# A change to a kernel

A Trainium2 kernel in raw Bass. Each change is traced through the code before it is run; then its result is given, and at the end why.

## The inputs

From the reference program:

~~~python
D_MODEL = 1024
BATCH = 1
SEQ = 512
DEPTH = 2
N_MIXERS = 2
N_REC_LAYERS = (DEPTH + 1) // 2
N_ATT_LAYERS = DEPTH // 2
EPS = 1e-6
D_RNN = D_MODEL
RG_BLOCKS = 4
RG_BW = D_RNN // RG_BLOCKS
CONV_W = 4
RG_C = 8.0
H_ATT = 16
D_QK = 64
D_V = 64
D_LAT = 128
H_IDX = 8
D_IDX = 64
TOPK_MAX = 256
Q_BLOCK = 128
ATT_SCALE = D_QK ** -0.5
IDX_W_SCALE = (H_IDX ** -0.5) * (D_IDX ** -0.5)
ATT_IN_SPLITS = [H_ATT * D_QK,
                 H_ATT * D_QK + D_LAT,
                 H_ATT * D_QK + D_LAT + H_IDX * D_IDX,
                 H_ATT * D_QK + D_LAT + H_IDX * D_IDX + D_IDX]
ATT_IN_DIM = ATT_IN_SPLITS[-1] + H_IDX
NUM_BUCKETS = 32
MAX_DISTANCE = 128
MAX_EXACT = NUM_BUCKETS // 2
D_FF = 4 * D_MODEL
DEPTH_2 = 1
GLA_HEADS = 4
GLA_KEY_DIM = D_MODEL // 2
GLA_VALUE_DIM = D_MODEL
GLA_HEAD_K = GLA_KEY_DIM // GLA_HEADS
GLA_HEAD_V = GLA_VALUE_DIM // GLA_HEADS
GATE_RANK = 16
GATE_NORMALIZER = 16.0
CHUNK = 64
POOL_GROUPS = 4
POOL_WIDTH = D_MODEL // 2
def setup_inputs(seed=0):
    out = dict(first_inputs(seed))
    for name, value in second_inputs(seed + 1).items():
        if name != "x":
            out[name + "_2"] = value
    return out
def setup_inputs(seed=0):
    import zlib
    import numpy as np
    out = dict(_drawn_inputs(seed))
    spreads = {}
    factors = {'rec_b_a': 8.0,
     'rec_b_x': 8.0,
     'att_kv_norm_g': 8.0,
     'rel_bias': 2.812,
     'b_decay_fwd_2': 4.916,
     'b_decay_bwd_2': 4.915,
     'gla_norm_2': 3.555,
     'pool_scale_2': 2.723,
     'norm_ffn_2': 2.672}
    for name, (base, spread) in spreads.items():
        noise = np.random.default_rng([zlib.crc32(name.encode()), seed]).standard_normal(out[name].shape)
        drawn = base * np.exp(spread * noise) if base else spread * noise
        out[name] = __import__('jax').numpy.asarray(drawn.astype(out[name].dtype))
    for name, factor in factors.items():
        out[name] = (out[name] * factor).astype(out[name].dtype)
    return out
~~~

## The kernel

This version passes the check below. Parts that the changes do not touch are left out, as marked.

~~~python
import concourse.bass as bass
from concourse import mybir
from contextlib import ExitStack
import numpy as np
F = mybir.dt.float32
R = mybir.dt.float32r
BF = mybir.dt.bfloat16
U32 = mybir.dt.uint32
ALU = mybir.AluOpType
ACT = mybir.ActivationFunctionType
KB = 1024
S = 512
FG = [(0, 8), (8, 8), (16, 6)]
class Ring:
    def __init__(self, banks, filled, emptied):
        self.banks, self.filled, self.emptied, self.slot = banks, filled, emptied, {}
    def add(self, *labels):
        for label in labels:
            assert label not in self.slot, label
            self.slot[label] = len(self.slot)
# ... lines 21 to 23 left out
    def bank(self, label):
        return self.banks[self.place(label)[0]]
# ... lines 26 to 36 left out
    def take(self, label):
        return self.emptied[self.place(label)[0]], 1
class Steps:
    def __init__(self, sem):
        self.sem, self.n = sem, 0
# ... lines 42 to 57 left out
def program(nc, I, out, scratch):
    ctx = ExitStack()
    def sem(name):
        return ctx.enter_context(nc.semaphore(name))
    base = (nc.sbuf_base + 255) // 256 * 256
    count = [0]
    def at(name, offset, shape, dt=F):
# ... lines 65 to 68 left out
        return nc.alloc_sbuf_tensor_at(f"{name}_{count[0]}", shape, dt, offset=base + offset)
# ... lines 70 to 90 left out
    def pool(name, kb, shape, dt=F):
        return at(name, o_pool + kb * KB, shape, dt)
# ... lines 93 to 113 left out
    ring = Ring(banks[:6], [sem(f"s_full{i}") for i in range(6)], [sem(f"s_free{i}") for i in range(6)])
# ... lines 115 to 153 left out
    ain, wo = I["att_w_in"][0, :, :], I["att_w_o"][0, :, :]
# ... lines 155 to 178 left out
    panels(("wo",), wo, 0, 1024)
# ... lines 180 to 217 left out
            if g < 3:
                blocks(("up", l, g + 1), 8)
            blocks(("dn", l, g), 8)
    ring.add(("x", 0, 0), ("x", 0, 1), "v0", *[("x", j, g) for j in range(1, 4) for g in range(2)], "v1", ("xr", 0), ("xr", 1), ("xr", 2),
             "root_x", ("xr", 3), "v2", *[("xr", m) for m in range(4, 8)])
    for m in range(4):
        u_end["xr", m] = ("xr", 2 * m + 1)
    for n in range(4):
        ring.add(*[("ga", n, g, j) for g in range(2) for j in range(2)])
        u_end["ga", n // 2 * 2] = ("ga", n, 1, 1)
    blocks(("gate",), 8)
    blocks(("ro",), 8)
    ring_mlp(0)
    pair("ckw", "c", "kw")
    ring.add("root_a")
    ring.add(("qi", 0), ("qi", 1), "wit", "cn", *dot_groups[0])
    u_end["qi", 0] = ("qi", 1)
    pair(("qi", 1), ("qi", 2), ("qi", 3))
    ring.add(*dot_groups[1], ("gv", 0), ("gv", 1))
    for m in range(8):
        if m < 6:
            ring.add(*dot_groups[m + 2])
        ring.add(("q", m))
        u_end["q", m // 2] = ("q", m)
# ... lines 242 to 254 stand in the diff
    ring_mlp(1)
    pair("lr", "lr")
    pair(("Q", 0), ("qk", 0), ("qk", 2))
    ring.add("ss", "ss2")
    pair(("K", 0), ("qk", 1), ("qk", 3))
    ring.add("rt", ("z", 0, 0), ("z", 0, 1))
    pair(("V", 0), ("v", 0, 0), ("v", 0, 1))
    pair(("V", 1), ("v", 1, 0), ("v", 1, 1))
    for h in range(4):
        ring.add(("sc", h, 0), ("sc", h, 1), ("kt", h, 0), ("kt", h, 1))
        if h == 0:
            pair(("Q", 1), ("qk", 4), ("qk", 6))
        else:
            ring.add(("on", h - 1, 0), ("on", h - 1, 1))
            pair(("R", h), ("r", 2 * h), ("r", 2 * h + 1))
        between = ("R", 0) if h == 0 else ("GA", h - 1)
        for g in range(2):
            ring.add(*[("kv", h, g, d, par) for d in range(2) for par in range(2)])
            ring.add(("r", g) if h == 0 else ("gz", 2 * (h - 1) + g))
        u_end[between] = ("r", 1) if h == 0 else ("gz", 2 * (h - 1) + 1)
        if h < 3:
            ring.add(("z", h + 1, 0), ("z", h + 1, 1))
        if h == 0:
            pair(("K", 1), ("qk", 5), ("qk", 7))
        elif h < 3:
# ... lines 280 to 303 left out
    blocks(("fd", 2), 7)
    ring.add(*[("y", 0, j) for j in range(4)], ("fd", 2, 7), *[("y", 1, j) for j in range(4)], "rt2")
    u_end["fd", 2, 3] = ("fd", 2, 7)
    ends = [u_end[label] for label, u in sorted(u_of.items(), key=lambda x: x[1])]
    s_v0, s_v1, s_v2, s_xin = sem("s_v0"), sem("s_v1"), sem("s_v2"), [sem(f"s_xin{b}") for b in range(4)]
    s_const = sem("s_const")
    CONST = {name: i + 1 for i, name in enumerate(["ident0", "identb0", "ones", "onesc", "eps", "ident", "identb",
                                                   "maskf0", "maskb0", "maskf1", "masks", "maskb1", "maskb2"])}
    s_ahi, s_alo = sem("s_ahi"), sem("s_alo")
    FILL = {"rec": 0, "mlp0": 8, "att": 16, "mlp1": 24, "gla": 32, "ffn": 40}
    s_sq = sem("s_sq")
    SQ = {"mlp0": 0, "att": 8, "mlp1": 16, "ffn": 24, "out": 32}
    s_rstd = sem("s_rstd")
    RSTD = {"mlp0": 1, "att": 2, "mlp1": 3, "gla": 4, "ffn": 5}
    s_dve, s_act = sem("s_dve_steps"), sem("s_act_steps")
    s_ssq, s_ssd, s_diag, s_vec = sem("s_ssq"), sem("s_ssd"), sem("s_diag"), sem("s_vec")
    s_xc, s_xch, s_xcl, s_spl, s_spl2 = sem("s_xc"), sem("s_xch"), sem("s_xcl"), sem("s_spl"), sem("s_spl2")
    s_v, s_dec, s_a2, s_w1, s_r, s_ux, s_scan = (sem(n) for n in ("s_v", "s_dec", "s_a2", "s_w1", "s_r", "s_ux", "s_scan"))
    s_gelu, s_tap = sem("s_gelu"), sem("s_tap")
    s_mix, s_yh, s_yl = sem("s_mix"), sem("s_yh"), sem("s_yl")
    s_q, s_hhi, s_hlo = sem("s_q"), sem("s_hhi"), sem("s_hlo")
    s_uk, s_uv, s_sc, s_oh, s_kk = (sem(n) for n in ("s_uk", "s_uv", "s_sc", "s_oh", "s_kk"))
    s_g = [sem(f"s_g{i}") for i in range(2)]
    s_kkd, s_csq, s_c = (sem(n) for n in ("s_kkd", "s_csq", "s_c"))
# ... lines 328 to 334 stand in the diff
    s_std, s_var, s_x2, s_sz = sem("s_std"), sem("s_var"), sem("s_x2"), sem("s_sz")
    s_abs, s_ln, s_cum, s_ex, s_ke, s_qe, s_xl, s_exl, s_kd = (sem(n) for n in (
        "s_abs", "s_ln", "s_cum", "s_ex", "s_ke", "s_qe", "s_xl", "s_exl", "s_kd"))
    s_st, s_o, s_osq, s_gno, s_gns, s_on, s_o2h, s_o2l = (sem(n) for n in ("s_st", "s_o", "s_osq", "s_gno", "s_gns", "s_on", "s_o2h", "s_o2l"))
    s_rth, s_sr, s_ta, s_m, s_uz, s_po = (sem(n) for n in ("s_rth", "s_sr", "s_ta", "s_m", "s_uz", "s_po"))
    s_m2, s_mg, s_mgh, s_mgl = (sem(n) for n in ("s_m2", "s_mg", "s_mgh", "s_mgl"))
    s_ft, s_fgate, s_fu = sem("s_ft"), sem("s_fgate"), sem("s_fu")
    s_y, s_rtok, s_sq7, s_yt = sem("s_y"), sem("s_rtok"), sem("s_sq7"), sem("s_yt")
    s_out = [sem(f"s_out{j}") for j in range(4)]
    xtok = pool("xtok", 0, [128, 4, 1024])
    xsq = pool("xsq", 16, [128, 1024])
    diag = pool("diag", 20, [128, 4, 128])
    ssq = pool("ssq", 22, [128, 8])
    xsd = pool("xsd", 24, [128, 1024])
    NT = 94
    sqt, sqa, std, rstd = (pool(n, NT + 2 * i, [128, S]) for i, n in enumerate(("sqt", "sqa", "std", "rstd")))
    gt = [pool("gt", 102 + 2 * i, [128, S]) for i in range(2)]
    XC = pool("XC", 0, [128, 8, S])
    XCh, XCl = pool("XCh", 16, [128, 8, S], R), pool("XCl", 32, [128, 8, S], R)
    G = pool("G", 48, [128, 8, S])
    pads = [pool("pads", 84 + 2.25 * i, [128, 3 + S]) for i in range(3)]
    TR = pool("TR", 64, [128, 8, S])
    U = pool("U", 32, [128, 8, S])
    YSh, YSl = pool("YSh", 16, [128, 8, S], R), pool("YSl", 32, [128, 8, S], R)
    tmp = [pool("tmp", 80 + 2 * i, [128, S]) for i in range(6)]
    Hhi = [pool("Hhi", 32 * i, [128, 8, S], R) for i in range(2)]
    Hlo = [pool("Hlo", 16 + 32 * i, [128, 8, S], R) for i in range(2)]
    ht = [pool("ht", 64 + 2 * i, [128, S]) for i in range(4)]
    hq = [pool("hq", 72 + 2 * i, [128, S]) for i in range(4)]
    KT, VT = at("KT", o_ahi, [128, 8, S]), at("VT", o_alo, [128, 4, 1024])
    OSh, OSl = pool("OSh", 0, [128, 8, S], R), pool("OSl", 16, [128, 8, S], R)
    qi = pool("qi", 32, [128, 4, S])
    kk = pool("kk", 40, [128, S])
    rel = [pool("rel", 42 + 2 * i, [128, S]) for i in range(4)] + [pool("rel", 18 + 2 * i, [128, S]) for i in range(4)]
    w_uk = pool("w_uk", 50, [128, 8, 128])
    GB = pool("GB", 32, [128, 16, S])
    QT = pool("QT", 64, [128, 8, S])
# ... lines 372 to 377 stand in the diff
    wk_off = [0, 128, 384, 768]
    work = pool("work", 84, [128, 1280])
    pen = pool("pen", 89, [128, 1280], BF)
    wiT = pool("wiT", 91.5, [128, S])
    wit = pool("wit", 93.5, [128, 4, 8])
    t8 = pool("t8", 93.625, [128, 3, 8])
    stat = pool("stat", 93.75, [128, 8, 4])
    w_uv = pool("w_uv", 94, [128, 16, 64])
    rb = pool("rb", 58, [32, 16])
    oh = pool("oh", 60, [32, 640])
    gv = pool("gv", 102, [16, 640])
    sqb, sqt2 = gt
    QK = pool("QK", 0, [128, 8, S])
    V = pool("V", 16, [128, 4, 4, 256])
    lr = pool("lr", 32, [96, S])
    CM = pool("CM", 34, [128, 8, 64])
    wdec = pool("wdec", 36, [96, 512])
    SR = pool("SR", 48, [128, 8, S])
    O2h, O2l = pool("O2h", 48, [128, 8, S], R), pool("O2l", 0, [128, 8, S], R)
    t1_, t2_, cum, qe, ke = ([pool(n, 64 + 12 * d + 2 * i, [128, S]) for d in range(2)] for i, n in enumerate(("t1", "t2", "cum", "qe", "ke")))
    sc_t = [pool("sc_t", 74 + 12 * d, [128, 4, 128]) for d in range(2)]
    kdt = [pool("kdt", 72 + 12 * d, [128, 4, 128]) for d in range(2)]
    ST = [pool("ST", 88, [128, 7, 256]), pool("ST", 40, [128, 7, 256])]
    On = pool("On", 96, [128, 4, 256])
# ... lines 402 to 413 left out
    ft = [pool("ft", 80 + 2 * i, [128, S]) for i in range(4)]
    Y = at("Y", o_ahi, [128, 8, S])
    YT = pool("YT", 64, [128, 4, 1024])
    cmv = CM[:, :, :].rearrange("p a c -> p (a c)")
    tiles = [(j, h) for j in range(4) for h in range(16)]
    fcount = {}
    for g in range(3):
        for j in range(FG[g][1]):
            fcount[g, j] = len(fcount)
    state_order = [list(range(7)), list(range(7, 0, -1))]
    def state_pairs(g, d, par):
        ns = (4 * g + par, 4 * g + 2 + par) if d == 0 else (7 - 4 * g - par, 5 - 4 * g - par)
        return [n for n in ns if n in state_order[d]]
    def state_frees(i):
        return i not in (0, 1, 4)
    def state_done(h, d, i):
        if state_frees(i):
            return ring.free(("kv", h, i // 4, d, i % 2))
        return s_st, 6 * h + (2 * d + i + 1 if i < 4 else 5 + d)
    dots = [label[1:] for group in dot_groups for label in group]
    def scored(dot):
        j, h = dot
        if h == 0:
            return s_relw, {1: 1, 2: 2, 3: 3, 0: 11}[j]
# ... lines 438 to 443 stand in the diff
    def whole(u):
        return max(k.stop for k, _, _ in units[u]), max(n.stop for _, n, _ in units[u])
    def sync_program(e):
        def load(u):
            s = u % 2
            if u >= 2:
                e.wait_ge(s_lo[s], u // 2)
            if u == u_of["wo", 2]:
                e.wait_ge(*ring.full(("t", 63)))
            for k, n, src in units[u]:
                e.dma_start(stage[s][:, k, n], src).then_inc(s_w[s], 16)
        xin = I["x"].rearrange("o (b p) n -> p (o b) n", p=128)
        e.dma_start(xtok[:, 0, :], xin[:, 0, :]).then_inc(s_xin[0], 16)
        e.dma_start(rows0[:, :], I["norm_mix_g"].rearrange("l (c p) -> (l c) p", p=128)).then_inc(s_v0, 16)
        e.dma_start(stage[0][:, :, 0:128], units[0][0][2][:, :, 0:128]).then_inc(s_load_a, 16)
        for b in range(1, 4):
            e.dma_start(xtok[:, b, :], xin[:, b, :]).then_inc(s_xin[b], 16)
        e.dma_start(stage[0][:, :, 128:256], units[0][0][2][:, :, 128:256]).then_inc(s_w[0], 16)
        for u in range(1, len(units)):
            load(u)
        oview = out.rearrange("o (b p) n -> p (o b) n", p=128)
        for j in range(4):
            e.wait_ge(s_yt, j + 1)
            e.wait_ge(*ring.free(("y", 1, j)))
# ... lines 468 to 471 left out
    def gpsimd_program(e):
# ... lines 473 to 559 left out
        causal(3, *scored((3, 7)))
        lo(52)
        for h in range(1, 8):
            add_score(0, h)
        causal(0, *scored((0, 7)))
        def bias_load(h0, h1, i):
            src = bass.AP(scratch.tensor, 640 * h0, [[1, 128], [640, h1 - h0], [1, S]])
            e.dma_start(GB[:, h0:h1, :], src).then_inc(s_g[i], 16)
        e.wait_ge(*ring.full(("uk", 1)))
        e.wait_ge(*ring.full(("dot", 0, 7)))
        e.wait_ge(s_sc, 16)
        bias_load(0, 8, 0)
        bias_load(8, 16, 1)
        def penalty(j):
            wsl, psl = work[:, wk_off[j]:wk_off[j] + (j + 1) * 128], pen[:, wk_off[j]:wk_off[j] + (j + 1) * 128]
            if j:
                e.wait_ge(s_found, (j + 1) * 16 - 16)
                e.tensor_scalar(psl, wsl, -3.2e38, -1e30, ALU.is_gt, ALU.mult).then_inc(s_pen[j], 1)
            else:
                e.wait_ge(s_sco[0], 1)
                e.tensor_scalar(psl, wsl, -2.9e38, -1e30, ALU.is_lt, ALU.mult).then_inc(s_pen[j], 1)
        penalty(0)
        penalty(1)
        lo(53)
# ... lines 584 to 589 stand in the diff
        e.wait_ge(s_osl, 8)
        for m in range(8):
            square("mlp1", m, ring.free(("wo", m)))
        relu_squared(1)
        for m in range(1, 8):
            for i, (acc, t) in enumerate(((sqa, sqt), (sqb, sqt2))):
                e.wait_ge(s_tsa, 2 * m + i + 1)
                if m > 1:
                    e.wait_ge(s_tsp, 2 * (m - 2) + i + 1)
                e.tensor_tensor(acc[:, :], acc[:, :], t[:, :], ALU.add).then_inc(s_tsp, 1)
        e.wait_ge(*ring.full(("dn", 1, 3, 7)))
        e.memset(CM[:, :, :], 1.0).then_inc(s_cm, 1)
        e.wait_ge(s_cm, 1)
        e.memset(CM[:, :, 0:1], 0.0).then_inc(s_cm, 1)
        e.memset(wdec[:, :], 0.0).then_inc(s_cm, 1)
        e.wait_ge(s_cm, 3)
        e.dma_start(wdec[0:16, :], I["w_decay_up_fwd_2"][0, :, :]).then_inc(s_wd, 16)
        e.dma_start(wdec[80:96, :], I["w_decay_up_bwd_2"][0, :, :]).then_inc(s_wd, 16)
        def decayed_keys(h):
            e.wait_ge(*ring.free(("qk", 2 * h + 1)))
            for d in range(2):
                e.wait_ge(s_ex, 4 * h + 2 * d + 2)
                e.tensor_tensor(ke[d][:, :], QK[:, 2 * h + 1, :], t2_[d][:, :], ALU.mult).then_inc(s_ke, 1)
        def remaining_keys(h):
# ... lines 614 to 645 left out
    def tensor_program(e):
# ... lines 647 to 776 left out
        def dots_of(group):
            for label in group:
                _, j, h = label
# ... lines 780 to 790 left out
        e.wait_ge(s_oh, 32)
        for i in range(2):
            ps = begin(("gv", i))
            e.matmul(ps[0:16, 0:320], rb[:, :], oh[:, i * 320:(i + 1) * 320], start=True, stop=True).then_inc(*ring.put(("gv", i)))
        for m in range(8):
            if m < 6:
                dots_of(dot_groups[m + 2])
            if m % 2 == 0:
                s = take_unit(("q", m // 2))
            product(("q", m), s, m % 2 * 128, Ahi, Alo)
            if m == 3:
                e.wait_ge(s_uk, 16)
                for i in range(2):
                    transposes(("uk", i), [w_uk[:, 4 * i + c, :] for c in range(4)])
        e.wait_ge(s_c, 1)
        e.wait_ge(*ring.free(("uk", 0)))
        e.wait_ge(*ring.free(("uk", 1)))
        for c in range(8):
            ps = begin(("K", c))
            e.matmul(ps[:, :], ukT[:, c, :], cT[:, :], start=True, stop=True).then_inc(*ring.put(("K", c)))
        def values_of(j, i):
            ps = begin(("val", j, i))
            if j == 0 and i == 0:
                e.wait_ge(s_uv, 16)
# ... lines 815 to 825 stand in the diff
                if j == 0:
# ... lines 827 to 837 stand in the diff
            g, c = t // 4, t % 4
            if t % 4 == 0 and g >= 2:
                e.wait_ge(s_osl, g - 1)
            if t % 4 == 0:
                e.wait_ge(*ring.free(("val", j, h // 8)))
            e.wait_ge(*ring.free(("t", 2 * t)))
            e.wait_ge(*ring.free(("t", 2 * t + 1)))
# ... lines 845 to 851 stand in the diff
            if m % 2 == 0 and half == 0:
                take_unit(("wo", m // 2))
            s = u_of["wo", m // 2]
            ps = ring.bank(("wo", m)) if half else begin(("wo", m))
            for k in range(4 * half, 4 * half + 4):
                i = three(ps[:, :], hi_of(s)[:, k, m % 2 * 128:m % 2 * 128 + 128], lo_of(s)[:, k, m % 2 * 128:m % 2 * 128 + 128],
# ... lines 858 to 882 stand in the diff
        gemm(("wo",), 4, OSh, OSl, None, 0, first=4)
        mlp(1)
        s = take_unit("lr")
        product("lr", s, 0, Ahi, Alo, width=96, ready=s_alo, n0=FILL["gla"])
        s = take_unit(("Q", 0))
        product(("qk", 0), s, 0, Ahi, Alo)
        product(("qk", 2), s, 128, Ahi, Alo)
        ps = begin("ss")
        e.wait_ge(s_tsp, 14)
        e.matmul(ps[:, :], ones[:, :], sqa[:, :], start=True, stop=True).then_inc(*ring.put("ss"))
        ps = begin("ss2")
        e.matmul(ps[:, :], ones[:, :], sqb[:, :], start=True, stop=True).then_inc(*ring.put("ss2"))
        s = take_unit(("K", 0))
        product(("qk", 1), s, 0, Ahi, Alo)
        product(("qk", 3), s, 128, Ahi, Alo)
        ps = begin("rt")
        e.wait_ge(s_rstd, RSTD["gla"])
        for j in range(4):
            t = e.matmul(ps[:, j:j + 1], rstd[0:1, j * 128:(j + 1) * 128], ones[0:1, 0:1], start=True, stop=True)
        t.then_inc(*ring.put("rt"))
        def decays(h):
            if h == 0:
                e.wait_ge(*ring.free("lr"))
                e.wait_ge(s_wd, 32)
# ... lines 907 to 965 left out
        for h in range(4):
# ... lines 967 to 988 left out
            elif h < 3:
# ... lines 990 to 1042 left out
    def scalar_program(e):
        st = Steps(s_act)
        def hi(u):
# ... lines 1046 to 1050 left out
            e.activation(hi_of(u)[:, 0:nk, 0:n], stage[s][:, 0:nk, 0:n], ACT.Copy).then_inc(s_hi, 1)
        def scaled_hi(m, gc):
            e.activation(Ahi[:, m, :], X[:, m, :], ACT.Identity, scale=gc).then_inc(s_ahi, 1)
        def std_of(label, n):
            e.wait_ge(*ring.full(label))
            e.activation(std[:, :], ring.bank(label)[:, :], ACT.Sqrt, bias=epsc[:, 0:1], scale=1.0 / n).then_inc(*ring.take(label))
        def copy_x(j):
            label = ("x", j, 0)
            e.wait_ge(*ring.full(label))
            e.activation(X[:, 0:4, j * 128:(j + 1) * 128], ring.bank(label)[:, :].rearrange("p (c t) -> p c t", c=4), ACT.Copy).then_inc(*ring.take(label))
# ... lines 1061 to 1071 left out
        e.activation(whi[0][:, :, 0:128], stage[0][:, :, 0:128], ACT.Copy).then_inc(s_hi_a, 1)
# ... lines 1073 to 1076 left out
        e.activation(whi[0][:, :, 128:256], stage[0][:, :, 128:256], ACT.Copy).then_inc(s_hi, 1)
# ... lines 1078 to 1099 left out
        def gates(n):
            for g in range(2):
                for j in range(2):
                    c, label = 2 * n + j, ("ga", n, g, j)
                    e.wait_ge(*ring.full(label))
                    if g == 0:
                        e.activation(TR[:, c, :], ring.bank(label)[:, :], ACT.Tanh, bias=half[:, c:c + 1], scale=0.5).then_inc(*ring.take(label))
                    else:
                        if c > 1:
                            e.wait_ge(s_v, c - 1)
                        e.activation(tmp[c % 2][:, :], ring.bank(label)[:, :], ACT.Tanh, bias=half[:, 8 + c:9 + c], scale=0.5).then_inc(*ring.take(label))
        first_tap(0)
        for m in range(8):
# ... lines 1113 to 1119 left out
            e.activation(XCh[:, m, :], XC[:, m, :], ACT.Copy).then_inc(s_xch, 1)
# ... lines 1121 to 1130 left out
        def y_high(c):
            e.wait_ge(s_mix, c + 1)
            e.activation(YSh[:, c, :], XC[:, c, :], ACT.Copy).then_inc(s_yh, 1)
# ... lines 1134 to 1168 left out
        def mlp(l, step):
            def up(g):
                for what, m in product_order(8):
# ... lines 1172 to 1175 left out
                    if what == "e":
                        n = 8 * g + m
                        e.wait_ge(*ring.free(("up", l, g, m)))
                        if m == 0 and g < 2:
                            e.wait_ge(*ring.full((("ro", 7), ("wo", 7))[l]))
                        elif m == 0:
# ... lines 1182 to 1203 left out
        e.activation(cvar[:, :], ring.bank("cn")[:, :], ACT.Sqrt, bias=epsc[:, 0:1], scale=1.0 / 128).then_inc(*ring.take("cn"))
        def weighted(group):
            for label in group:
                _, j, h = label
# ... lines 1208 to 1211 left out
                e.activation(rel[h][:, 0:nk], ring.bank(label)[:, 0:nk], ACT.Relu).then_inc(*ring.take(label))
                if h == 0 or j in (3, 0):
# ... lines 1214 to 1217 left out
                    e.activation(to, rel[h][:, 0:nk], ACT.Copy, scale=wit[:, j, h:h + 1]).then_inc(s_relw, 1)
# ... lines 1219 to 1221 left out
        for i in range(2):
            e.wait_ge(*ring.full(("gv", i)))
            e.activation(gv[:, i * 320:(i + 1) * 320], ring.bank(("gv", i))[0:16, 0:320], ACT.Copy).then_inc(*ring.take(("gv", i)))
        for m in range(8):
            if m < 6:
                weighted(dot_groups[m + 2])
            if m % 2 == 0 and m:
                hi(u_of["q", m // 2] + 1)
            if m == 3:
                e.wait_ge(s_sc, 16)
                for i in range(2):
                    e.wait_ge(*ring.full(("uk", i)))
                    e.activation(ukT[:, 4 * i:4 * i + 4, :].rearrange("p a c -> p (a c)"), ring.bank(("uk", i))[:, :], ACT.Copy).then_inc(*ring.take(("uk", i)))
        hi(u_of["wo", 0] + 1)
        for c in range(8):
            e.wait_ge(*ring.full(("K", c)))
            e.activation(KT[:, c, :], ring.bank(("K", c))[:, :], ACT.Copy, scale=64 ** -0.5).then_inc(*ring.take(("K", c)))
        def copy_values(j):
            label = ("val", j, 0)
            e.wait_ge(*ring.full(label))
            e.activation(VT[:, j, 0:512], ring.bank(label)[:, :], ACT.Copy).then_inc(*ring.take(label))
        def exponent(i):
            j, h = tiles[i]
            p = p_of(i)
            e.wait_ge(*ring.free(("s", i)))
            e.activation(p, p, ACT.Exp, bias=stat[:, i % 8, 0:1], scale=-1.0, accum_out=stat[:, i % 8, 1:2]).then_inc(s_exp, 1)
# ... lines 1248 to 1274 stand in the diff
            if what == "e":
                e.wait_ge(*ring.free(("wo", m)))
                scaled_hi(m, c1("mlp1", m))
        def for_gla(m):
            if m == 0:
                e.wait_ge(*ring.full(("up", 1, 3, 7)))
            scaled_hi(m, gfm[:, m:m + 1])
            if m == 7:
                hi(u_of["lr"] + 1)
            for i, (acc, t, kw) in enumerate(((sqa, sqt, {}), (sqb, sqt2, {"scale": c1("fin1", m)}))):
                if m > 1:
                    e.wait_ge(s_tsp, 2 * (m - 2) + i + 1)
                e.activation((t if m else acc)[:, :], X[:, m, :], ACT.Square, **kw).then_inc(s_tsa, 1)
        mlp(1, for_gla)
        hi(u_of["Q", 0] + 1)
        e.wait_ge(*ring.full("ss"))
        e.activation(std[:, :], ring.bank("ss")[:, :], ACT.Sqrt, bias=epsc[:, 0:1], scale=1.0 / 1024).then_inc(s_std, 1)
        e.wait_ge(*ring.free("ss2"))
        e.activation(sqt2[:, :], sqb[:, :], ACT.Sqrt).then_inc(s_var, 1)
        hi(u_of["K", 0] + 1)
        hi(u_of["K", 0] + 2)
        def decays(h):
            for d in range(2):
                e.wait_ge(*ring.full(("z", h, d)))
# ... lines 1299 to 1320 left out
        def copy_v(h):
            if h == 0:
                e.wait_ge(*ring.free("rt"))
            for jj in range(2):
                label = ("v", h, jj)
                e.wait_ge(*ring.full(label))
                e.activation(V[:, h, 2 * jj, :], ring.bank(label)[:, 0:256], ACT.Copy, scale=rtok[:, 2 * jj:2 * jj + 1]).then_inc(*st.inc())
                e.wait_ge(*st.now())
                e.activation(V[:, h, 2 * jj + 1, :], ring.bank(label)[:, 256:512], ACT.Copy, scale=rtok[:, 2 * jj + 1:2 * jj + 2]).then_inc(*ring.take(label))
        def copy_kdt(h):
            for d in range(2):
                e.wait_ge(*ring.full(("kt", h, d)))
                e.activation(kdt[d][:, :, :].rearrange("p a c -> p (a c)"), ring.bank(("kt", h, d))[:, :], ACT.Copy).then_inc(*ring.take(("kt", h, d)))
# ... lines 1334 to 1357 left out
        def out_scaled(h):
            e.wait_ge(s_gns, h + 1)
            for j in range(4):
                e.activation(On[:, j, :], banks[6 + j // 2][:, j % 2 * 256:j % 2 * 256 + 256], ACT.Copy, scale=oss[:, 4 + j:5 + j]).then_inc(s_on, 1)
        def out_hi(h):
            for c in (2 * h, 2 * h + 1):
                e.wait_ge(*ring.free(("on", h, c - 2 * h)))
                e.activation(O2h[:, c, :], QK[:, c, :], ACT.Copy).then_inc(s_o2h, 1)
# ... lines 1366 to 1371 left out
        for h in range(4):
# ... lines 1373 to 1392 left out
            elif h < 3:
# ... lines 1394 to 1415 left out
        def merged(m):
            e.wait_ge(s_mg, m + 1)
            e.activation(MGh[:, m, :], TA[:, m, :], ACT.Copy, scale=0.5).then_inc(s_mgh, 1)
# ... lines 1419 to 1431 left out
        def ffn_up(g):
            for j in range(0, FG[g][1], 2):
# ... lines 1434 to 1441 left out
                for i in range(2):
# ... lines 1443 to 1446 left out
                    e.activation(Hhi[g % 2][:, j + i, :], fu[n % 4][:, :], ACT.Copy).then_inc(s_hhi, 1)
        ffn_up(0)
        for g in range(3):
            if g < 2:
                ffn_up(g + 1)
            for what, m in product_order(8):
                if what == "w" and u_of["fd", g, m] + 1 < len(units):
                    hi(u_of["fd", g, m] + 1)
                if what == "e" and g == 2:
# ... lines 1456 to 1459 left out
                    if m == 6:
                        for j in range(4):
                            label = ("y", 0, j)
                            e.wait_ge(*ring.full(label))
                            e.activation(YT[:, j, 0:512], ring.bank(label)[:, :], ACT.Copy).then_inc(*ring.take(label))
                        e.activation(oss[:, 7:8], epsc[:, 0:1], ACT.Sqrt).then_inc(*st.inc())
        e.wait_ge(*ring.full("rt2"))
        e.activation(rtok[:, :], ring.bank("rt2")[:, 0:4], ACT.Sqrt, bias=epsc[:, 0:1], scale=1.0 / 1024).then_inc(*ring.take("rt2"))
        e.wait_ge(s_rtok, 1)
        for j in range(4):
            label = ("y", 1, j)
            e.wait_ge(*ring.full(label))
            e.activation(YT[:, j, 512:1024], ring.bank(label)[:, :], ACT.Copy, scale=rtok[:, j:j + 1]).then_inc(*ring.take(label))
    def vector_program(e):
# ... lines 1474 to 1484 left out
        def add_x(label, m):
            e.wait_ge(*ring.full(label))
            e.tensor_tensor(X[:, m, :], X[:, m, :], ring.bank(label)[:, :], ALU.add).then_inc(*ring.take(label))
        def scale_out(dst, label):
            e.wait_ge(*ring.full(label))
            e.tensor_tensor(dst, ring.bank(label)[0:dst.shape[0], :], rstd[0:dst.shape[0], :], ALU.mult).then_inc(*ring.take(label))
# ... lines 1491 to 1494 left out
        def copy_x(j):
            label = ("x", j, 1)
            e.wait_ge(*ring.full(label))
            e.tensor_copy(X[:, 4:8, j * 128:(j + 1) * 128], ring.bank(label)[:, :].rearrange("p (c t) -> p c t", c=4)).then_inc(*ring.take(label))
# ... lines 1499 to 1505 left out
        e.tensor_copy(cols0[:, :], ring.bank("v0")[:, 0:16]).then_inc(*ring.take("v0"))
# ... lines 1507 to 1514 left out
        e.tensor_copy(cols1[:, 0:nr1], ring.bank("v1")[:, 0:nr1]).then_inc(*ring.take("v1"))
# ... lines 1516 to 1537 left out
        e.tensor_copy(rstd[:, :], ring.bank("root_x")[:, :]).then_inc(*ring.take("root_x"))
# ... lines 1539 to 1548 left out
        for m in range(8):
# ... lines 1550 to 1554 left out
            if m == 3:
                e.wait_ge(*ring.full("v2"))
                e.tensor_copy(cols2[:, 0:nr2], ring.bank("v2")[:, 0:nr2]).then_inc(*ring.take("v2"))
# ... lines 1558 to 1661 left out
        def mlp(l, step):
            def up(g):
                for what, m in product_order(8):
# ... lines 1665 to 1668 left out
                    if what == "e":
# ... lines 1670 to 1674 left out
                        e.scalar_tensor_tensor(ht[n % 4][:, :], ring.bank(label)[:, :], 0.0, rstd[:, :], ALU.max, ALU.mult).then_inc(*ring.take(label))
# ... lines 1676 to 1698 left out
        e.scalar_tensor_tensor(wiT[64:72, :], ring.bank("kw")[64:72, :], float(8 ** -0.5 * 64 ** -0.5), rstd[64:72, :], ALU.mult, ALU.mult).then_inc(*ring.take("kw"))
# ... lines 1700 to 1702 left out
        e.tensor_copy(wit[:, :, :], ring.bank("wit")[:, 0:32].rearrange("p (j h) -> p j h", h=8)).then_inc(*ring.take("wit"))
# ... lines 1704 to 1731 left out
                    yield
        search = rounds()
        for m in range(8):
            scale_out(QT[:, m, :], ("q", m))
            for h in range(4):
                if m < 2 and (m or h):
                    score(2, 4 * m + h)
            for _ in range((4, 4, 7, 8, 4, 4, 4, 3)[m]):
                next(search)
        def soften(i):
            j, h = tiles[i]
            nk = (j + 1) * 128
            p, s4, label = p_of(i), stat[:, i % 8, :], ("s", i)
            e.wait_ge(*ring.full(label))
            if j == 0 and h in (0, 8):
                e.wait_ge(s_g[h // 8], 16)
            if i > 7:
                e.wait_ge(*ring.full(("t", i - 8)))
            if i == 16:
                e.wait_ge(*ring.full(("val", 3, 1)))
            e.tensor_tensor_reduce(out=p, in0=ring.bank(label)[:, 0:nk], in1=GB[:, h, 127 + 128 * j::-1], scale=-1.0, scalar=3.0e38,
                                   op0=ALU.add, op1=ALU.min, accum_out=s4[:, 0:1]).then_inc(*ring.take(label))
        def over_sum(i):
            e.wait_ge(s_exp, i + 1)
# ... lines 1756 to 1763 stand in the diff
            e.wait_ge(s_osh, g + 1)
            e.tensor_tensor(OSl[:, c0_:c0_ + 4, rows], banks[6 + g % 2][:, :].rearrange("p (c q) -> p c q", c=4), f32(OSh[:, c0_:c0_ + 4, rows]),
                            ALU.subtract).then_inc(s_osl, 1)
        def copy_values(j):
# ... lines 1768 to 1794 stand in the diff
                lo(u_of["wo", m] + 1)
            if what == "e":
                add_x(("wo", m), m)
                e.wait_ge(*ring.free(("wo", m)))
                scaled_lo("mlp1", m, c1("mlp1", m))
        e.tensor_tensor(gfm[:, :], c1("fin1", 0, 8), c2("mix2", 0, 8), ALU.mult).then_inc(s_vec, 1)
        mlp(1, lambda m: scaled_lo("gla", m, gfm[:, m:m + 1]))
        lo(u_of["lr"] + 1)
        lo(u_of["Q", 0] + 1)
        e.wait_ge(s_std, 1)
        e.tensor_scalar(sqt2[:, :], ring.bank("ss")[:, :], 1e-6 / 1024, 1e-12, ALU.mult, ALU.add).then_inc(*ring.take("ss"))
        e.wait_ge(*ring.full("ss2"))
        e.wait_ge(*ring.free("ss"))
        e.scalar_tensor_tensor(sqb[:, :], ring.bank("ss2")[:, :], 1.0 / 1024, sqt2[:, :], ALU.mult, ALU.add).then_inc(*ring.take("ss2"))
        e.wait_ge(s_var, 1)
        e.reciprocal(rstd[:, :], sqt2[:, :]).then_inc(s_rstd, 1)
        e.wait_ge(s_rstd, RSTD["gla"])
        scale_out(lr[:, :], "lr")
        scale_out(QK[:, 0, :], ("qk", 0))
        scale_out(QK[:, 2, :], ("qk", 2))
        lo(u_of["K", 0] + 1)
        scale_out(QK[:, 1, :], ("qk", 1))
        scale_out(QK[:, 3, :], ("qk", 3))
        e.wait_ge(*ring.full("rt"))
        e.tensor_copy(rtok[:, :], ring.bank("rt")[:, 0:4]).then_inc(*ring.take("rt"))
# ... lines 1820 to 1822 left out
        def decays(h):
            for d in range(2):
# ... lines 1825 to 1827 left out
                e.tensor_scalar(t1_[d][:, :], ring.bank(("z", h, d))[:, :], negb[:, d * 4 + h:d * 4 + h + 1], 0.0, ALU.add, ALU.min).then_inc(*ring.take(("z", h, d)))
# ... lines 1829 to 1851 left out
        def masked(h):
# ... lines 1853 to 1855 left out
            elif h > 1:
                e.wait_ge(s_o, 2 * h - 2)
            for d in range(2):
# ... lines 1859 to 1863 left out
                for j in range(4):
                    i = e.copy_predicated(sc_t[h % 2][:, j, :], mk, ring.bank(label)[:, j * 128:(j + 1) * 128])
                    if j == 3:
                        i.then_inc(*ring.take(label))
        def states(h, g):
            for d in range(2):
                order = state_order[d]
                where = {n: (("kv", h, g, d, par), i) for par in range(2) for i, n in enumerate(state_pairs(g, d, par))}
                for n in order[4 * g:4 * g + 4]:
# ... lines 1873 to 1881 left out
                    op.then_inc(*(ring.take(label) if state_frees(i) else (s_st, 1)))
# ... lines 1883 to 1898 left out
        def gated(h):
            e.wait_ge(s_kd, 2 * h + 2)
            for x in range(2):
# ... lines 1902 to 1904 left out
                e.scalar_tensor_tensor(QK[:, c, :], ring.bank(label)[:, :], gnh[:, c:c + 1], SR[:, c, :], ALU.mult, ALU.mult).then_inc(*ring.take(label))
# ... lines 1906 to 1916 left out
        for h in range(4):
# ... lines 1918 to 1947 left out
            elif h < 3:
# ... lines 1949 to 1984 left out
        def branch(m):
# ... lines 1986 to 1988 left out
            e.scalar_tensor_tensor(TA[:, m, :], TA[:, m, :], 1.0, ring.bank(label)[:, :], ALU.add, ALU.mult).then_inc(*ring.take(label))
# ... lines 1990 to 1996 left out
        for c in range(8):
# ... lines 1998 to 2000 left out
            e.scalar_tensor_tensor(M[:, c, :], M[:, c, :], 1.0, ring.bank(label)[:, :], ALU.add, ALU.mult).then_inc(*ring.take(label))
# ... lines 2002 to 2016 left out
        def ffn_up(g):
            for j in range(0, FG[g][1], 2):
# ... lines 2019 to 2030 left out
                for i in range(2):
                    n, label = fcount[g, j + i], ("fu", g, j + i)
                    e.wait_ge(*ring.full(label))
                    e.scalar_tensor_tensor(fu[n % 4][:, :], ring.bank(label)[:, :], 0.5, rstd[:, :], ALU.mult, ALU.mult).then_inc(*ring.take(label))
# ... lines 2035 to 2093 left out
~~~

## The check

Each version is built for the chip and then run in the instruction-level simulator with its race detector on. The run must end, and the outputs must be finite and agree with the reference within bounds. A version can fail by a data race, a semaphore race, a deadlock, NaN or inf, wrong values, a read of memory that it has not written, or a refusal by the build. The simulator fills memory that was never written with NaN and refuses most reads of bytes that still belong to an earlier tile.

## Change 1, to the kernel above

~~~diff
--- before.py
+++ after.py
@@ -242,13 +242,13 @@
         if m == 3:
             ring.add(("uk", 0), ("uk", 1))
     ring.add(*[("K", c) for c in range(8)])
-    for t in range(34):
-        if t < 32:
-            ring.add(("s", 2 * t), ("s", 2 * t + 1))
-        if t < 8:
-            ring.add(("val", t // 2, t % 2))
-        if t >= 2:
-            ring.add(("t", 2 * t - 4), *([("wo", 0)] if t == 33 else []), ("t", 2 * t - 3))
+    for t in range(17):
+        if t < 16:
+            ring.add(*[("s", 4 * t + x) for x in range(4)])
+        if t < 4:
+            ring.add(("val", t, 0), ("val", t, 1))
+        if t >= 1:
+            ring.add(("t", 4 * t - 4), ("t", 4 * t - 3), *([("wo", 0)] if t == 16 else []), ("t", 4 * t - 2), ("t", 4 * t - 1))
     ring.add(*[("wo", m) for m in range(1, 8)])
     for m in range(4):
         u_end["wo", m] = ("wo", 2 * m + 1)
@@ -328,7 +328,7 @@
     s_pen, s_found = [sem(f"s_pen{j}") for j in range(4)], sem("s_found")
     s_sco = [sem(f"s_sco{j}") for j in range(4)]
     s_rel, s_relp, s_relw = sem("s_rel"), sem("s_relp"), sem("s_relw")
-    s_exp, s_rec, s_p, s_pv = (sem(n) for n in ("s_exp", "s_rec", "s_p", "s_pv"))
+    s_exp, s_rec, s_p, s_pd, s_pv = (sem(n) for n in ("s_exp", "s_rec", "s_p", "s_pd", "s_pv"))
     s_osh, s_osl = sem("s_osh"), sem("s_osl")
     s_tsa, s_tsp = sem("s_tsa"), sem("s_tsp")
     s_wd, s_wp, s_ic, s_cm = sem("s_wd"), sem("s_wp"), sem("s_ic"), sem("s_cm")
@@ -372,6 +372,7 @@
     pt = [pool("pt", kb, [128, S]) for kb in (80, 82, 94, 96)] + [at("pt", o_stage + (8 + 2 * i) * KB, [128, S]) for i in range(4)]
     pt0 = [pool("pt0", 2 * i + 1.5, [128, 128]) for i in range(8)]
     pT = [pool("pT", 98 + 2 * i, [128, 4, 128]) for i in range(4)]
+    pTx = pool("pTx", 64, [128, 8, S])
     cT = pool("cT", 80, [128, S])
     cvar = pool("cvar", 82, [128, S])
     ukT = pool("ukT", 102, [128, 8, 128])
@@ -438,6 +439,15 @@
         return (s_rel, 7 * (j - 1) + h) if j in (1, 2) else (s_relp, 7 * (3 - j) // 3 + h)
     def by_dve(i):
         return tiles[i][0] == 3 and i % 2 == 1
+    def scaled_by_dve(i):
+        return i % 4 == 3
+    def pT_of(i):
+        j, b = tiles[i][0], i % 8
+        if j < 2:
+            return pT[b // 2][:, 2 * (b % 2):2 * (b % 2) + j + 1, :]
+        if b < 4:
+            return pT[b][:, 0:j + 1, :]
+        return pTx[:, 4 * (b % 2):4 * (b % 2) + j + 1, (b - 4) // 2 * 128:(b - 4) // 2 * 128 + 128]
     def p_of(i):
         j = tiles[i][0]
         return (pt[i % 8] if j else pt0[i % 8])[:, 0:(j + 1) * 128]
@@ -584,6 +594,8 @@
         lo(54)
         penalty(2)
         for i, (j, h) in enumerate(tiles):
+            if scaled_by_dve(i):
+                continue
             e.wait_ge(s_rec, i + 1)
             p = p_of(i)
             e.tensor_scalar(p, p, stat[:, i % 8, 2:3], None, ALU.mult).then_inc(s_p, 1)
@@ -815,11 +827,11 @@
             e.matmul(ps[:, :], cT[:, j * 128:(j + 1) * 128], w_uv[:, 8 * i:8 * i + 8, :].rearrange("p h v -> p (h v)"),
                      start=True, stop=True).then_inc(*ring.put(("val", j, i)))
         def logits(t):
-            j = tiles[2 * t][0]
+            j = tiles[4 * t][0]
             nk = (j + 1) * 128
-            if t % 8 == 0:
+            if t % 4 == 0:
                 e.wait_ge(s_pen[j], 1)
-            for i in (2 * t, 2 * t + 1):
+            for i in range(4 * t, 4 * t + 4):
                 h = tiles[i][1]
                 p0 = (h % 2) * 64
                 ps = begin(("s", i))
@@ -827,11 +839,14 @@
                     e.wait_ge(*ring.free(("K", h // 2)))
                     e.wait_ge(*ring.free(("q", h // 2)))
                 e.matmul(ps[:, 0:nk], QT[p0:p0 + 64, h // 2, j * 128:(j + 1) * 128], KT[p0:p0 + 64, h // 2, 0:nk], start=True, stop=False)
-            for i in (2 * t, 2 * t + 1):
+            for i in range(4 * t, 4 * t + 4):
                 e.matmul(ring.bank(("s", i))[:, 0:nk], identb[:, :], pen[:, wk_off[j]:wk_off[j] + nk], start=False, stop=True).then_inc(*ring.put(("s", i)))
         def turn_p(i):
             j, h = tiles[i]
-            e.wait_ge(s_p, i + 1)
+            if scaled_by_dve(i):
+                e.wait_ge(s_pd, i // 4 + 1)
+            else:
+                e.wait_ge(s_p, i // 4 * 3 + i % 4 + 1)
             transposes(("t", i), [p_of(i)[:, k * 128:(k + 1) * 128] for k in range(j + 1)])
         def gather(t):
             j, h = tiles[2 * t]
@@ -845,7 +860,7 @@
             for k in range(j + 1):
                 for x in range(2):
                     i = e.matmul(banks[6 + g % 2][64 * x:64 * x + 64, c * 128:(c + 1) * 128], VT[:, k, (h + x) * 64:(h + x + 1) * 64],
-                                 pT[(2 * t + x) % 4][:, k, :], start=(k == 0), stop=(k == j))
+                                 pT_of(2 * t + x)[:, k, :], start=(k == 0), stop=(k == j))
                     if k == j:
                         i.then_inc(s_pv, 1)
         def out_half(m, half):
@@ -858,25 +873,30 @@
                           OSh[:, k, :], OSl[:, k, :], k == 0, k == 7)
             if half:
                 i.then_inc(*ring.put(("wo", m)))
-        for t in range(32 + 3):
-            if t < 32:
-                logits(t)
-            if t < 8:
-                values_of(t // 2, t % 2)
-            if 2 <= t < 34:
-                turn_p(2 * t - 4)
-                if t == 33:
-                    gather(30)
-                    e.wait_ge(s_osl, 7)
-                    out_half(0, 0)
-                turn_p(2 * t - 3)
-            if t == 34:
-                out_half(1, 0)
-                gather(31)
-                out_half(2, 0)
-                out_half(3, 0)
-            elif 3 <= t < 33:
-                gather(t - 3)
+        for t in range(16):
+            logits(t)
+            if t < 4:
+                values_of(t, 0)
+                values_of(t, 1)
+            if t >= 1:
+                for i in range(4 * t - 4, 4 * t):
+                    turn_p(i)
+            if t >= 2:
+                gather(2 * t - 4)
+                gather(2 * t - 3)
+        turn_p(60)
+        turn_p(61)
+        gather(28)
+        gather(29)
+        e.wait_ge(s_osl, 7)
+        out_half(0, 0)
+        turn_p(62)
+        turn_p(63)
+        out_half(1, 0)
+        gather(30)
+        gather(31)
+        out_half(2, 0)
+        out_half(3, 0)
         e.wait_ge(s_osl, 8)
         for m in range(4):
             out_half(m, 1)
@@ -1248,27 +1268,27 @@
         def copy_pT(i):
             j, h = tiles[i]
             e.wait_ge(*ring.full(("t", i)))
-            if i > 3:
-                e.wait_ge(s_pv, i - 3)
-            e.activation(pT[i % 4][:, 0:j + 1, :].rearrange("p a c -> p (a c)"), ring.bank(("t", i))[:, 0:(j + 1) * 128], ACT.Copy).then_inc(*ring.take(("t", i)))
+            if i > 7:
+                e.wait_ge(s_pv, i - 7)
+            e.activation(pT_of(i), ring.bank(("t", i))[:, 0:(j + 1) * 128].rearrange("p (a c) -> p a c", c=128), ACT.Copy).then_inc(*ring.take(("t", i)))
         def copy_out_hi(g):
             j, c0_ = g // 2, g % 2 * 4
             e.wait_ge(s_pv, 8 * g + 8)
             e.activation(OSh[:, c0_:c0_ + 4, j * 128:(j + 1) * 128], banks[6 + g % 2][:, :].rearrange("p (c q) -> p c q", c=4), ACT.Copy).then_inc(s_osh, 1)
-        for t in range(32 + 3):
+        for t in range(18):
             if t == 0:
                 copy_values(0)
-            if t < 32:
-                exponent(2 * t)
-                exponent(2 * t + 1)
-            if t < 8 and t % 2 == 0 and t:
-                copy_values(t // 2)
-            if 2 <= t < 34:
-                copy_pT(2 * t - 4)
-                if not by_dve(2 * t - 3):
-                    copy_pT(2 * t - 3)
-            if t >= 3 and (t - 3) % 4 == 3:
-                copy_out_hi((t - 3) // 4)
+            for x in (0, 2):
+                if t < 16:
+                    exponent(4 * t + x)
+                    exponent(4 * t + x + 1)
+                for i in (4 * t - 4 + x, 4 * t - 3 + x):
+                    if 1 <= t < 17 and not by_dve(i):
+                        copy_pT(i)
+            if 0 < t < 4:
+                copy_values(t)
+            if t >= 3 and t % 2 == 1:
+                copy_out_hi((t - 3) // 2)
         for what, m in product_order(8):
             if what == "w" and m:
                 hi(u_of["wo", m] + 1)
@@ -1756,8 +1776,8 @@
             e.reciprocal(stat[:, i % 8, 2:3], stat[:, i % 8, 1:2]).then_inc(s_rec, 1)
         def copy_pT(i):
             e.wait_ge(*ring.full(("t", i)))
-            e.wait_ge(s_pv, i - 3)
-            e.tensor_copy(pT[i % 4][:, :, :].rearrange("p a c -> p (a c)"), ring.bank(("t", i))[:, :]).then_inc(*ring.take(("t", i)))
+            e.wait_ge(s_pv, i - 7)
+            e.tensor_copy(pT_of(i), ring.bank(("t", i))[:, :].rearrange("p (a c) -> p a c", c=128)).then_inc(*ring.take(("t", i)))
         def out_lo(g):
             j, c0_ = g // 2, g % 2 * 4
             rows = slice(j * 128, (j + 1) * 128)
@@ -1768,27 +1788,31 @@
             label = ("val", j, 1)
             e.wait_ge(*ring.full(label))
             e.tensor_copy(VT[:, j, 512:1024], ring.bank(label)[:, :]).then_inc(*ring.take(label))
-        for t in range(32 + 3):
-            if t < 32:
-                soften(2 * t)
-                if t:
-                    over_sum(2 * t - 1)
-                soften(2 * t + 1)
-                over_sum(2 * t)
-            if t == 32:
-                over_sum(63)
-            if 2 <= t < 34 and by_dve(2 * t - 3):
-                copy_pT(2 * t - 3)
-            if t < 8 and t % 2 == 1:
-                copy_values(t // 2)
-            if t in (2, 5, 8, 10, 12, 14, 16, 17, 18, 19):
+        def scale_p(i):
+            e.wait_ge(s_rec, i + 1)
+            p = p_of(i)
+            e.tensor_scalar(p, p, stat[:, i % 8, 2:3], None, ALU.mult).then_inc(s_pd, 1)
+        for t in range(17):
+            for x in range(4):
+                if t < 16:
+                    soften(4 * t + x)
+                    if x:
+                        over_sum(4 * t + x - 1)
+                if t >= 1 and by_dve(4 * t - 4 + x):
+                    copy_pT(4 * t - 4 + x)
+            if t < 16:
+                over_sum(4 * t + 3)
+                scale_p(4 * t + 3)
+            if t < 4:
+                copy_values(t)
+            if t >= 4 and t % 2 == 0:
+                out_lo((t - 4) // 2)
+            for _ in range({1: 1, 2: 1, 4: 1, 5: 1, 6: 1, 7: 1, 8: 2, 9: 2}.get(t, 0)):
                 next(search)
-            if t == 20:
+            if t == 10:
                 wsl = work[:, wk_off[3]:wk_off[3] + S]
                 e.wait_ge(s_found, 48)
                 e.tensor_scalar(pen[:, wk_off[3]:wk_off[3] + S], wsl, -3.2e38, -1e30, ALU.is_gt, ALU.mult).then_inc(s_pen[3], 1)
-            if t >= 7 and (t - 7) % 4 == 0:
-                out_lo((t - 7) // 4)
         out_lo(7)
         for what, m in product_order(8):
             if what == "w":
~~~

### Trace

1. Hunks in order.
- Ring order: trips of four `s`, two `val` (t<4), four `t`; `("wo", 0)` goes between `t` 61 and `t` 62.
- New semaphore `s_pd`.
- New `pTx` at pool 64 KiB, 16 KiB.
- New `scaled_by_dve`, `pT_of`.
- GpSimd skips tiles with i%4==3.
- PE: logits in fours, `turn_p` waits on `s_pd` or `s_p`, `gather` reads `pT_of`, new loop and tail.
- ACT: `copy_pT` waits `s_pv >= i-7`; new loop.
- DVE: the same wait, `scale_p`, new loop, search counts, `out_lo` places.

2. Ring order against PE order. PE trip t issues s 4t..4t+3, val (t,0),(t,1), then t 4t-4..4t-1. The tail issues t60, t61, `out_half(0, 0)`, t62, t63. The ring lists the same order. Agreement closes this.

3. Ring depth six. In a steady trip the slots are s0 s1 s2 s3 T0 T1 T2 T3. s0' reuses s2, s2' reuses T0, T0' reuses T2, T2' reuses s0'. T2 of trip t-1 is copied by ACT in trip t-1 after exponents of logits already issued. s0' is freed by `soften(4t)`, whose `full(("t", 4t-8))` was put in trip t-1. DVE's `copy_pT(4t-3)` follows `soften(4t+1)`, and t(4t-3) reuses T3 of trip t-1. The middle trips have no cycle.

4. Scaling counts. `s_p` skips i%4==3, so tile 4 expects 1*3+0+1=4, and tiles 0,1,2,4 give 4. `s_pd` for i=7 expects 2, after `scale_p(3)` and `scale_p(7)`. `scale_p` waits `s_rec >= i+1`, incremented by `over_sum(i)` just before. Every `p` is scaled once. `tensor_scalar` on SBUF with a [P,1] scalar is a legal DVE form.

5. Searches and penalty 3. The old extras were ten. The new ones sum 1+1+1+1+1+1+2+2=10, the last at t=9, before the `s_found` 48 wait at t=10. Logits for j=3 begin at t=12. Closed by the equal count.

6. Does `pTx` destroy live `QT`? Both are 64 KiB, [128, 8, 512]. `pT_of` touches only columns 0:256 (b=4,5 columns 0:128; b=6,7 columns 128:256), which are the queries of j=0 and j=1. First write is i=36; it waits for `full(("t", 36))`, a transpose behind logits 0..31 on PE. The Trainium skill's TensorE page says MATMULs start and complete in program order, so those reads are over. Logits of j=2,3 read columns 256:512. Safe.

7. Within one j, is `s_pv >= i-7` enough? Tile i and tile i-8 share b, and with equal j they occupy the same region. The count i-7 means tile i-8's last matmul is done. From j=0 to j=1 the half slots are the same, so tile 16 reuses only tile 8's place. Sound there.

8. From j=1 to j=2 the mapping changes. For j=1, `pT[b // 2][:, 2 * (b % 2):...]`: tile 28 (b=4) is pT[2][:, 0:2], tile 29 (b=5) is pT[2][:, 2:4]. For j=2 and b<4, `pT[b][:, 0:j + 1, :]`: tile 34 (b=2) is pT[2][:, 0:3]. So tile 34 overlaps tiles 28 and 29, not tile 26. Its wait is `s_pv >= 27`, which tile 26's matmul meets.

9. Does another line order this write after the reads of 28 and 29? PE trip 8 runs gather(12), gather(13), covering tiles 24..27. Trip 9 runs logits(9), turn_p(32..35), then gather(14) for tiles 28 and 29. `full(("t", 34))` is put before gather(14), so it proves nothing about it. For tiles 32 and 33 the order does hold: their overlaps are 24..27, gathered in trip 8 before t32.

10. Other orderings on ACT. In trip 9 ACT runs exponent(36), (37), copies 32 and 33, exponent(38), (39), copies 34 and 35. Exponents 38 and 39 wait for DVE softening; soften(39) waits `full(("t", 31))`. DVE's latest `out_lo` before that is out_lo(2) in trip 8, tied to `s_pv` 24. `copy_out_hi(3)`, which needs `s_pv` 32, comes after the copies. No wait reaches gather(14).

11. The reverse direction: does gather(14) wait for copy 34? It waits for t28 and t29 freed. Before it, begin t34 and begin t35 wait for s36 and s37 freed, and turn_p(35) waits `s_pd >= 9`. None concerns copy 34. Thus ACT's write of pT[2][:, 0:3] and PE's read of tiles 28 and 29 are unordered; tile 35 does the same to pT[3], tiles 30 and 31. The pairs exist on every schedule. If the write lands first, the values are also wrong.

12. Output accumulation. `copy_out_hi(g)` runs at t=2g+3 with `s_pv` 8g+8, and gather(4g+3) is in that trip. gather(4g) needs `s_osl` g-1 from out_lo(g-2), at DVE trip 2g. This closes inside the loop.

13. The tail. PE runs gather(29), then `e.wait_ge(s_osl, 7)`, then turn_p(62), turn_p(63). The seventh increment is out_lo(6), at DVE t=16. In that trip the x loop comes first: x=3 is `copy_pT(63)`, by DVE since j=3 and 63 is odd, waiting `full(("t", 63))`. That transpose stands behind PE's wait. By t=14 only out_lo(0..5) have run, so `s_osl` is 6. PE and DVE wait on each other: a certain deadlock, but at the end of attention.

14. Weighing. Two faults stand. The unordered overwrite of pT[2] and pT[3] occurs in trip 9, with both accesses executed long before trip 16. The deadlock in the tail is certain on every schedule but later. The race detector should speak first, over the pT bytes of tiles 34 and 28; should it miss that pair, the run would stop in the tail. The forecast is a data race.

Verdict before the run: it fails with a data race (chance of passing: 2 in 100).

### Result

The version failed with a data race.

~~~text
RaceCondition: Single-core race (core 0)
WRITE(pT_108_156) without proper synchronization with prior op READ(pT_108_156) which is PE instruction #2900, but this WRITE is only synchronized with PE instructions through #2896.
Prior Instruction I-4802 :  PE Matmult wait:S[s_free5]>=42 out=[dt.float32@bank7_set+256:[[512, 64], [1, 128]]] in=[dt.float32@pT_108_156_set:[[512, 128], [1, 128]], dt.float32@VT_74_122_set+768:[[4096, 128], [1, 64]]] start_tensor_calc=True stop_tensor_calc=False tile_size=(128, 64) tile_position=(0, 0) 
Current Instruction I-11869 : ACT Activation wait:S[s_pv]>=27 out=[dt.float32@pT_108_156_set:[[512, 128], [1, 384]]] in=[dt.float32@bank2_set:[[512, 128], [1, 384]], 0, 1, 0] func=ActivationFunctionType.Copy  update:S[s_free2]++1
~~~

## Trying a fix

Steps 8 to 11 found it: the ACT write waiting `s_pv` >= 27 is tile 34, and PE #2900 is `gather(14)` reading tile 28, beyond #2896. Tile 35 slips likewise. Doubled counts for tiles 32 to 35 cover both halves. Step 13's deadlock also needs `out_lo(6)` before `copy_pT(63)`.

~~~diff
--- before.py
+++ after.py
@@ -1270,5 +1270,5 @@
             e.wait_ge(*ring.full(("t", i)))
             if i > 7:
-                e.wait_ge(s_pv, i - 7)
+                e.wait_ge(s_pv, 2 * i - 38 if 32 <= i < 36 else i - 7)
             e.activation(pT_of(i), ring.bank(("t", i))[:, 0:(j + 1) * 128].rearrange("p (a c) -> p a c", c=128), ACT.Copy).then_inc(*ring.take(("t", i)))
         def copy_out_hi(g):
@@ -1794,4 +1794,6 @@
             e.tensor_scalar(p, p, stat[:, i % 8, 2:3], None, ALU.mult).then_inc(s_pd, 1)
         for t in range(17):
+            if t >= 4 and t % 2 == 0:
+                out_lo((t - 4) // 2)
             for x in range(4):
                 if t < 16:
@@ -1806,6 +1808,4 @@
             if t < 4:
                 copy_values(t)
-            if t >= 4 and t % 2 == 0:
-                out_lo((t - 4) // 2)
             for _ in range({1: 1, 2: 1, 4: 1, 5: 1, 6: 1, 7: 1, 8: 2, 9: 2}.get(t, 0)):
                 next(search)
~~~

Tiles 32 to 35 now wait for 26, 28, 30 and 32, the last readers of both half slots. `gather(14)` and `gather(15)` need no copy from 34 on, so no cycle forms. Each `out_lo` needs only trip t-1 of PE and ACT, so `s_osl` reaches 7 before `copy_pT(63)`. The remaining risk is an ordering in left-out lines; a pass is likely. Chance of passing: 86 in 100.

The patched version passed the check.

The patch cures both faults. The pass bears out the `2 * i - 38` counts, and the tail runs to its end, though neither hunk ran alone and the patched version was not run on a chip. It adds some order: `out_lo` now stands before the x loop in every even trip from 4, where only trip 16, which has no `soften` calls, needed that. The copies of tiles 34 and 35 now wait for gather(14) and gather(15) respectively, which the bytes that they overwrite require.

## Why change 1 failed

The rule comes from the message: a write must be synchronized with the earlier reads of its bytes. In the passing kernel `pT[i % 4]` used one map for every j, so `i - 3` named the true previous owner.

The second fault breaks another rule: an increment must not stand, in its engine's program order, behind a wait that only the engine awaiting it can satisfy, by an instruction that comes after that engine's own wait.

A chip would be exposed to the race too: the Trainium skill's architecture page says engines synchronize only through semaphores and calls unsynced access to one memory a real hazard. Corrupted values were not shown.

The trace in hindsight. The forecast was right, with the pair of tiles that it named. Steps 8 and 9 decided it, and they hold. One figure in step 6 is false as a size: `pTx` and `QT` both start at pool 64 KiB, but each takes 16 KiB per partition, as step 1 says of `pTx`. The step's conclusion does not depend on it.

Steps 3 and 11 rest on the six-bank slot order, whose `place` lines are left out.

The deadlock of step 13 holds in the code but was not seen in a run, since the race stopped the check first.

To carry over. When a buffer's slot map depends on a tile's size class, recount the reuse wait at each change of class: list which earlier tiles own the bytes, and check that the semaphore count, or another order ahead of the write, covers the last read of them. Tiles 32 and 33 had such an order already, by the transposes that their copies wait for; tiles 34 and 35 did not.
